# A change to a kernel

A Trainium2 kernel in Tile for eight cores. Each change is traced through the code before it is run; then its result is given, and at the end why.

## The inputs

From the reference program:

~~~python
D_MODEL = 1024
BATCH = 1
SEQ = 512
DEPTH = 1
CTX_LEN = 256
GRID_W = 64
HG_HEADS = 8
HG_DK = 128
HG_DV = 128
HG_WK = HG_HEADS * HG_DK
HG_WV = HG_HEADS * HG_DV
HG_CHUNK = 32
RT_HEADS = 8
RT_DK = D_MODEL // RT_HEADS
RT_DV = 2 * D_MODEL // RT_HEADS
RT_WK = RT_HEADS * RT_DK
RT_WV = RT_HEADS * RT_DV
RT_CHUNK = 64
ROPE_BASE = 10000.0
D_FF = ((8 * D_MODEL // 3 + 255) // 256) * 256
EPS = 1e-6
GN_EPS = 1e-5
_SPLIT_SIZES = (HG_WK, HG_WK, HG_WK, HG_WV, HG_WV, RT_WK, RT_WK, RT_WV, RT_WV, D_MODEL, D_MODEL)
D_IN = sum(_SPLIT_SIZES)
_SPLIT_POINTS = tuple(int(v) for v in np.cumsum(_SPLIT_SIZES)[:-1])
kernel_name = "hybrid_hgrn2_retention_dit_block"
_drawn_inputs = setup_float32
def setup_float32(seed: int = 0) -> dict:
    key = jax.random.key(0)
    ks = jax.random.split(key, 24)
    f32 = jnp.float32
    def nrm(k, shape, scale):
        return jax.random.normal(k, shape, f32) * scale
    gamma = 1.0 - 2.0 ** (-5.0 - jnp.arange(RT_HEADS, dtype=f32))
    theta0 = jnp.log(gamma) - jnp.log1p(-gamma)
    return {
        "x": nrm(ks[0], (BATCH, SEQ, D_MODEL), 1.0),
        "c": nrm(ks[1], (BATCH, D_MODEL), 1.0),
        "ctx": nrm(ks[2], (BATCH, CTX_LEN, D_MODEL), 1.0),
        "c_ctx": nrm(ks[3], (D_MODEL,), 1.0),
        "w_mod": nrm(ks[4], (DEPTH, D_MODEL, 6 * D_MODEL), 0.5 * D_MODEL ** -0.5),
        "b_mod": nrm(ks[5], (DEPTH, 6 * D_MODEL), 0.02),
        "norm1_w": 1.0 + nrm(ks[6], (DEPTH, D_MODEL), 0.02),
        "norm2_w": 1.0 + nrm(ks[7], (DEPTH, D_MODEL), 0.02),
        "w_in": nrm(ks[8], (DEPTH, D_MODEL, D_IN), D_MODEL ** -0.5),
        "hg_lb_fwd": nrm(ks[9], (DEPTH + 1, HG_WK), 0.1),
        "hg_lb_bwd": nrm(ks[10], (DEPTH + 1, HG_WK), 0.1),
        "hg_norm_w": 1.0 + nrm(ks[11], (DEPTH, HG_WV), 0.02),
        "rt_theta_fwd": theta0 + nrm(ks[12], (DEPTH, RT_HEADS), 0.1),
        "rt_theta_bwd": theta0 + nrm(ks[13], (DEPTH, RT_HEADS), 0.1),
        "w_proj_hgrn": nrm(ks[14], (DEPTH, HG_WV, D_MODEL), HG_WV ** -0.5),
        "w_proj_ret": nrm(ks[15], (DEPTH, RT_WV, D_MODEL), RT_WV ** -0.5),
        "w_out": nrm(ks[16], (DEPTH, D_MODEL, D_MODEL), D_MODEL ** -0.5),
        "w_ffn_gate": nrm(ks[17], (DEPTH, D_MODEL, D_FF), D_MODEL ** -0.5),
        "w_ffn_up": nrm(ks[18], (DEPTH, D_MODEL, D_FF), D_MODEL ** -0.5),
        "w_ffn_down": nrm(ks[19], (DEPTH, D_FF, D_MODEL), D_FF ** -0.5),
        "final_norm_w": 1.0 + nrm(ks[20], (D_MODEL,), 0.02),
    }
def setup_float32(seed=0):
    import zlib
    import numpy as np
    out = dict(_drawn_inputs(seed))
    spreads = {}
    factors = {'norm1_w': 8.0,
     'norm2_w': 8.0,
     'hg_lb_fwd': 8.0,
     'hg_lb_bwd': 8.0,
     'hg_norm_w': 8.0,
     'final_norm_w': 2.949}
    for name, (base, spread) in spreads.items():
        noise = np.random.default_rng([zlib.crc32(name.encode()), seed]).standard_normal(out[name].shape)
        drawn = base * np.exp(spread * noise) if base else spread * noise
        out[name] = __import__('jax').numpy.asarray(drawn.astype(out[name].dtype))
    for name, factor in factors.items():
        out[name] = (out[name] * factor).astype(out[name].dtype)
    return out
def setup_inputs():
    return {k: jnp.asarray(v).astype(jnp.bfloat16) for k, v in setup_float32(0).items()}
~~~

## The kernel

This version passes the check below. Parts that the changes do not touch are left out, as marked.

~~~python
import numpy as np
import ml_dtypes
import concourse.bass as bass
from concourse import mybir
from concourse.libnrt import PhysicalAddress, get_dma_mask_from_physical, logical_to_physical_core_id
BF = mybir.dt.bfloat16
F32 = mybir.dt.float32
U8 = mybir.dt.uint8
ACT = mybir.ActivationFunctionType
ALU = mybir.AluOpType
GROUPS = [list(range(8))]
D = 1024
L = 512
LC = 256
DFF = 2816
EPS = 1e-6
GN_EPS = 1e-5
CH = ("core_a", "core_b", "hbm")
def input_shard_spec():
    return {
        "x": (None, CH, None),
        "ctx": (None, CH, None),
        "c": (None, CH),
        "c_ctx": (CH,),
        "w_mod": (None, CH, None),
        "hg_lb_fwd": (None, CH),
        "hg_lb_bwd": (None, CH),
        "hg_norm_w": (None, CH),
        "rt_theta_fwd": (None, CH),
# ... lines 30 to 33 left out
def _consts():
# ... lines 35 to 46 left out
    for fn in (np.cos, np.sin):
        v = fn(ang).T
        row = np.concatenate([v[0:32, 0::64], np.ones((32, 8), np.float32)])
        cl = np.concatenate([np.ones((32, 64), np.float32), v[32:64, 0:64]])
        tab = np.concatenate([row, cl], axis=1)
        tabs.append(np.concatenate([tab, tab]))
    rope = np.concatenate(tabs + [rot], axis=1).astype(bf)
    return rope
def _to_root(arm):
    def phys(r):
        return logical_to_physical_core_id(arm.logical - arm.logical % 8 + r, arm.node_id_4, trn_type="TRN2")
    root = phys(0)
    masks = [get_dma_mask_from_physical(phys(r), root) for r in range(8)]
    rank = arm.logical % 8
    return rank, masks[rank], PhysicalAddress.from_phys(root, node_id=arm.node_id_4), sum(bin(m).count("1") for m in masks[1:])
def kernel(tc, ins, outs):
    nc = tc.nc
# ... lines 64 to 66 left out
    pid = nc.sync.partition_id()
    dma = nc.sync.dma_start
    V, S, P, T = nc.vector, nc.scalar, nc.gpsimd, nc.tensor
    w_in, w_mod, b_mod = ins["w_in"], ins["w_mod"], ins["b_mod"]
    def after(a, b):
        tc.add_manual_dep(
            a.ins, b.ins.name,
            mybir.DependencyInfo(mybir.DependencyClass.Sync, mybir.DependencyReason.DATA), reason="order",
        )
    cp = tc.sbuf_pool(name="const", bufs=1)
    wp = tc.sbuf_pool(name="weights", bufs=1)
    psA = tc.psum_pool(name="psA", bufs=1)
    with cp as cp, wp as wp, psA as ps:
        def mm(name="mm"):
            return ps.tile([128, 512], F32, name=name, tag="mm", bufs=3)
        def scp(name="sc"):
            return ps.tile([128, 512], F32, name=name, tag="sc", bufs=2)
        s1 = tc.sbuf_pool(name="stage1", bufs=1)
        s1p = s1.__enter__()
        win = s1p.tile([128, 8, 1664], BF, name="win")
        hT = s1p.tile([128, 8, 768], BF, name="hT")
        rope = s1p.tile([128, 2, 512], BF, name="rope")
        wm2 = s1p.tile([128, 4096], BF, name="wm2")
        dst = s1p.tile([128, 896], F32, name="dst")
        dc1 = s1p.tile([128, 640], F32, name="dc1")
        wpa = wp.tile([128, 8, D], BF, name="wpa")
        wpb = wp.tile([128, 16, D], BF, name="wpb")
        wo = wp.tile([128, 8, D], BF, name="wo")
        wg = wp.tile([128, 8, 352], BF, name="wg")
        wu = wp.tile([128, 8, 352], BF, name="wu")
        sA = tc.sbuf_pool(name="stageA", bufs=1)
        sAp = sA.__enter__()
        order_a = tc.manual_schedule(
            engines={
                mybir.EngineType.SP, mybir.EngineType.Activation, mybir.EngineType.DVE, mybir.EngineType.Pool,
                mybir.EngineType.PE,
            }
        )
        order_a.__enter__()
        xr = cp.tile([96, D], BF, name="xr")
        ct = cp.tile([128, 2], BF, name="ct")
        ident = cp.tile([128, 128], BF, name="ident")
        wm1 = sAp.tile([128, 2048], BF, name="wm1")
        rows = cp.tile([60, 128], BF, name="rows")
        fnr = cp.tile([17, 128], BF, name="fnr")
        thr = cp.tile([1, 2], BF, name="thr")
        sdma, pdma = nc.scalar.dma_start, nc.gpsimd.dma_start
        onesf = cp.tile([128, 256], F32, name="onesf")
        epsc = cp.tile([128, 2], F32, name="epsc")
        ones = cp.tile([128, 128], BF, name="ones")
        zer = sAp.tile([128, 512], BF, name="zer")
        P.memset(epsc[:, 0:1], EPS)
        P.memset(epsc[:, 1:2], GN_EPS)
        iou = sAp.tile([128, 128], mybir.dt.int32, name="iou")
        ios = sAp.tile([128, 128], mybir.dt.int32, name="ios")
        P.iota(iou[:], [[1, 128]], base=0, channel_multiplier=0)
        P.iota(ios[:], [[0, 128]], base=0, channel_multiplier=1)
        pdma(out=thr[:, 0:1], in_=ins["rt_theta_fwd"][:, :])
        pdma(out=thr[:, 1:2], in_=ins["rt_theta_bwd"][:, :])
        pdma(out=rows[56:58, :], in_=ins["hg_lb_fwd"][:, :])
        pdma(out=rows[58:60, :], in_=ins["hg_lb_bwd"][:, :])
        sdma(out=ct[:, 0:1], in_=ins["c"][0, :].rearrange("(p o) -> p o", o=1))
        sdma(out=ct[:, 1:2], in_=ins["c_ctx"][:].rearrange("(p o) -> p o", o=1))
        S.preload_act_table_set("natural_log_exp_and_others")
        npm = sAp.tile([128, 2, 128], F32, name="npm")
        n0 = sAp.tile([128, 896], F32, name="n0")
        dc2 = sAp.tile([128, 640], F32, name="dc2")
        ev1 = sAp.tile([128, 9, 32], F32, name="ev1")
        KP = ((0, 2), (2, 5), (5, 8))
        xall = [sAp.tile([128, 8, b - a, 64], BF, name=f"xall{a}") for a, b in KP]
        call = cp.tile([128, 8, 8, 32], BF, name="call")
        cc1 = tc.collective(
            replica_groups=GROUPS, shared_outs=[ev1[:, 0:8, :]] + [t[:] for t in xall] + [call[:]], sems=5
        )
        cc = cc1.__enter__()
        dma(out=xr[0:64, :], in_=ins["x"][0, :, :])
        dma(out=xr[64:96, :], in_=ins["ctx"][0, :, :])
        dma(out=rows[0:48, :], in_=b_mod[0, :].rearrange("(r c) -> r c", c=128))
        dma(out=wm1[:], in_=w_mod[0, :, 0:2048])
        dma(out=rows[48:56, :], in_=ins["norm1_w"][0, :].rearrange("(r c) -> r c", c=128))
        ctm = cp.tile([128, 2], F32, name="ctm")
        P.tensor_scalar(ctm[:], ct[:], -80.0, None, ALU.max)
        P.iota(n0[:], [[1, 896]], base=-384, channel_multiplier=-1, allow_small_or_imprecise_dtypes=True)
        P.tensor_scalar(npm[:, 0, :], n0[:, 384:512], 0.0, None, ALU.max)
        P.tensor_scalar(npm[:, 1, :], n0[:, 384:512], 0.0, None, ALU.min)
        V.memset(zer[:], 0.0)
        V.memset(ones[:], 1.0)
        V.memset(onesf[:], 1.0)
        wrm = ps.tile([128, 512], F32, name="wrm", tag="o", bufs=3)
        for q in range(9):
            T.matmul(wrm[:], zer[:, 0:128], zer[:], start=True, stop=True)
        offs = dict(hq=0, hff=1024, hfb=2048, hi=3072, hg=4096, rq=5120, rk=6144, rv=7168, rg=9216, gab=11264)
        order = ["hff", "hfb", "hq", "hi", "rv", "rk", "rq", "hg", "rg", "gab"]
        col = {}
# ... lines 161 to 164 left out
        def load_win(n, k0=0, k1=8):
            w = 256 if n in ("rv", "rg", "gab") else 128
            return dma(
                out=win[:, k0:k1, col[n] : col[n] + w],
                in_=w_in[0, 128 * k0 : 128 * k1, bass.ds(pid * w + offs[n], w)].rearrange("(k p) c -> p k c", p=128),
            )
        load_win("hff", 0, 6)
        load_win("hfb", 0, 2)
        scc = cp.tile([128, 2], BF, name="scc")
        dmy = cp.tile([128, 1], F32, name="dmy")
        ssq = cp.tile([96, 1], F32, name="ssq")
        rst = cp.tile([96, 1], F32, name="rst")
        xn = sAp.tile([96, D], BF, name="xn")
        sg1 = cp.tile([128, 2], F32, name="sg1")
        ssb = cp.tile([96, 1], F32, name="ssb")
        sqt = sAp.tile([96, 320], BF, name="sqt")
        V.tensor_tensor(iou[:], iou[:], ios[:], ALU.bitwise_xor)
        V.tensor_scalar(ident[:], iou[:], 0.0, None, ALU.is_equal)
        V.scalar_tensor_tensor(
            xn[:, 0:704], xr[:, 0:704], 1.0, xr[:, 0:704], ALU.mult, ALU.mult, accum_out=ssq[:]
        )
        S.activation(sqt[:], xr[:, 704:1024], ACT.Square, accum_out=ssb[:])
        S.activation(ssb[:], ssb[:], ACT.Identity, scale=1.0 / D, bias=epsc[0:96, 0:1])
        S.activation(sg1[:], ctm[:], ACT.Exp, scale=-1.0)
        S.activation(rst[:], ssq[:], ACT.Ln, scale=1.0 / D, bias=ssb[:, 0:1])
        S.activation(rst[:], rst[:], ACT.Exp, scale=-0.5)
        S.activation(sg1[:], sg1[:], ACT.Ln, bias=onesf[:, 0:1])
        S.activation(sg1[:], sg1[:], ACT.Exp, scale=-1.0)
        for h in range(2):
            V.tensor_scalar(xn[:, 512 * h : 512 * h + 512], xr[:, 512 * h : 512 * h + 512], rst[:, 0:1], None, ALU.mult)
        P.tensor_tensor(scc[:], ct[:], sg1[:], ALU.mult)
        xsx = sAp.tile([128, 8, 64], BF, name="xsx")
        xsc = sAp.tile([128, 8, 32], BF, name="xsc")
        ms = cp.tile([128, 32], F32, name="ms")
        m1 = scp("m1")
        tps = []
        for hf in range(4):
            tp = ps.tile([128, 2, 96], BF, name="tp", tag="mm" if hf < 3 else "o", bufs=3)
            tps.append(tp)
            for k in range(2):
                kq = 2 * hf + k
                T.transpose(tp[:, k, :], xn[:, 128 * kq : 128 * kq + 128], ident[0:96, 0:96])
        for q in range(16):
            T.matmul(m1[:, 2 * q : 2 * q + 2], wm1[:, 128 * q : 128 * q + 128], scc[:], start=True, stop=True)
        V.tensor_copy(xsx[:, 0:2, :], tps[0][:, :, 0:64])
        V.tensor_copy(xsx[:, 2:4, :], tps[1][:, :, 0:64])
        V.tensor_copy(xsx[:, 4:6, :], tps[2][:, :, 0:64])
        V.tensor_copy(xsx[:, 6:8, :], tps[3][:, :, 0:64])
        msi = V.tensor_copy(ms[:], m1[:, 0:32])
        thp = scp("thp")
        cols = cp.tile([128, 60], F32, name="cols")
        T.matmul(thp[:, 0:2], ones[0:1, :], thr[:], start=True, stop=True)
        rpt = ps.tile([128, 60], BF, name="rpt", tag="sc", bufs=2)
        T.transpose(rpt[:], rows[:], ident[0:60, 0:60])
        V.tensor_copy(cols[:], rpt[:])
        bsl = ev1[:, 8, :].rearrange("p (s k v) -> p s k v", s=2, v=2)
        V.tensor_copy(bsl[:, 0], cols[:, 0:8].unsqueeze(2).to_broadcast([128, 8, 2]))
        V.tensor_scalar(bsl[:, 1], cols[:, 8:16].unsqueeze(2).to_broadcast([128, 8, 2]), 1.0, None, ALU.add)
        xoT = cp.tile([128, 8, 64], F32, name="xoT")
        tpo = ps.tile([128, 8, 64], BF, name="tpo", tag="o", bufs=3)
        for k in range(8):
            T.transpose(tpo[:, k, :], xr[0:64, 128 * k : 128 * k + 128], ident[0:64, 0:64])
        ho = cp.tile([128, 2], F32, name="ho")
        lg = cp.tile([128, 2], F32, name="lg")
        lab = cp.tile([128, 2], F32, name="lab")
        S.activation(lab[:], thp[:, 0:2], ACT.Abs)
        S.activation(lab[:], lab[:], ACT.Exp, scale=-1.0)
        S.activation(lab[:], lab[:], ACT.Ln, bias=onesf[:, 0:1])
        V.tensor_scalar(lg[:], thp[:, 0:2], 0.0, None, ALU.min)
        S.preload_act_table_set("exp_and_others")
        V.tensor_tensor(lg[:], lg[:], lab[:], ALU.subtract)
        bias2 = cp.tile([128, 2], F32, name="bias2")
        V.tensor_scalar(bias2[:, 0:1], lg[:, 0:1], 512.0, None, ALU.mult)
        V.tensor_scalar(bias2[:, 1:2], lg[:, 1:2], 256.0, None, ALU.mult)
        nlgb = cp.tile([128, 1], F32, name="nlgb")
        V.tensor_scalar(nlgb[:], lg[:, 1:2], -1.0, None, ALU.mult)
        for hf in range(4):
            V.tensor_copy(xsc[:, 2 * hf : 2 * hf + 2, :], tps[hf][:, :, 64:96])
        wrm = ps.tile([128, 512], F32, name="wrm", tag="o", bufs=3)
        for q in range(3):
            T.matmul(wrm[:], zer[:, 0:128], zer[:], start=True, stop=True)
        for q in range(4):
            T.matmul(wrm[:], zer[:, 0:128], zer[:], start=True, stop=True)
        S.activation(dc1[:], n0[:, 0:640], ACT.Exp, scale=lg[:, 0:1], bias=bias2[:, 0:1])
        S.activation(dc2[:], n0[:, 0:640], ACT.Exp, scale=nlgb[:, 0:1], bias=bias2[:, 1:2])
        dlb = cp.tile([128, 2], F32, name="dlb")
        lbv = cols[:, 56:60].rearrange("p (d a) -> p d a", a=2)
        V.tensor_tensor(dlb[:], lbv[:, :, 1], lbv[:, :, 0], ALU.subtract)
        tho = cp.tile([128, 2], F32, name="tho")
        S.activation(tho[:], dlb[:], ACT.Tanh, scale=0.5)
        S.activation(npm[:, 0, :], npm[:, 0, :], ACT.Exp, scale=lg[:, 0:1])
        S.activation(npm[:, 1, :], npm[:, 1, :], ACT.Exp, scale=nlgb[:, 0:1])
        S.activation(dst[:, 512:896], n0[:, 512:896], ACT.Exp, scale=lg[:, 0:1])
        S.activation(dst[:, 0:384], n0[:, 0:384], ACT.Exp, scale=nlgb[:, 0:1])
        S.copy(xoT[:], tpo[:])
        incs = []
        for h in range(3):
            incs.append(cc.remote_dma_broadcast_einops(
                xall[h][:].rearrange("p r k t -> p r (k t)"),
                xsx[:, KP[h][0] : KP[h][1], :].rearrange("p k t -> p (k t)"),
                remote_sem=cc.sems[1 + h], repeat="R p f -> S p R f",
            ))
            if h == 0:
                inc_m = cc.remote_dma_broadcast_einops(ev1[:, 0:8, :], ms[:], remote_sem=cc.sems[0], repeat="R p f -> S p R f")
        inc_c = cc.remote_dma_broadcast_einops(
            call[:].rearrange("p r k t -> p r (k t)"), xsc[:].rearrange("p k t -> p (k t)"),
            remote_sem=cc.sems[4], repeat="R p f -> S p R f",
        )
        masks = cp.tile([128, 7, 128], U8, name="masks")
        for lev in range(7):
            P.tensor_scalar(masks[:, lev, :], iou[:], float(1 << lev), None, ALU.is_ge)
        cc.wait_inc(cc.sems[0], inc_m, acquire=[ev1[:, 0:8, :]])
        for h in range(3):
            cc.wait_inc(cc.sems[1 + h], incs[h], acquire=[xall[h][:]])
        cc.wait_inc(cc.sems[4], inc_c, acquire=[call[:]])
        cc1.__exit__(None, None, None)
        after(load_win("hff", 6, 8), msi)
        load_win("hfb", 2, 8)
        load_win("hq")
        ropt = cp.tile([128, 272], BF, name="ropt")
        rot = ropt[:, 144:272]
        dma(out=ropt[:], in_=roped[:])
        load_win("rk")
        load_win("rq")
        for n in ("hi", "rv"):
            load_win(n)
        dma(out=fnr[0:8, :], in_=ins["final_norm_w"][:].rearrange("(r c) -> r c", c=128))
        dma(out=fnr[8:16, :], in_=ins["norm2_w"][0, :].rearrange("(r c) -> r c", c=128))
        dma(out=fnr[16:17, :], in_=ins["hg_norm_w"][:, :])
        m1s = cp.tile([128, 2, 8, 2], F32, name="m1s")
        V.tensor_reduce(
            m1s[:].rearrange("p s k v -> p (s k v)"), ev1[:].rearrange("p r c -> p c r"),
            mybir.AxisListType.X, ALU.add,
        )
        sh1 = m1s[:, 0, :, :]
        a1 = cp.tile([128, 8, 2], F32, name="a1")
        V.tensor_tensor(a1[:], m1s[:, 1, :, :], cols[:, 48:56].unsqueeze(2).to_broadcast([128, 8, 2]), ALU.mult)
        def affine(k, v):
            t0, t1 = (0, 512) if v == 0 else (512, 768)
            dest = hT[:, k, t0:t1].rearrange("p (r t) -> p r t", r=8)
            if v == 0:
                h = 0 if k < 2 else (1 if k < 5 else 2)
                src = xall[h][:, :, k - KP[h][0], :]
            else:
                src = call[:, :, k, :]
            return (P if v == 1 and k >= 4 else V).tensor_scalar(
                dest, src, a1[:, k, v : v + 1], sh1[:, k, v : v + 1], ALU.mult, ALU.add,
            )
# ... lines 313 to 316 left out
        nho = cp.tile([128, 2], F32, name="nho")
        omho = cp.tile([128, 2], F32, name="omho")
# ... lines 319 to 321 left out
        order_a.__exit__(None, None, None)
        order_b = tc.manual_schedule(engines={mybir.EngineType.SP})
        order_b.__enter__()
        for n in ("hg", "rg", "gab"):
            load_win(n)
        dma(out=wm2[:], in_=w_mod[0, :, 2048:6144])
        for tl, nm, n, st in ((wpb, "w_proj_ret", 16, 4), (wpa, "w_proj_hgrn", 8, 4), (wo, "w_out", 8, 4)):
            src = ins[nm][0].rearrange("(k p) c -> p k c", p=128)
            for k in range(0, n, st):
                dma(out=tl[:, k : k + st, :], in_=src[:, k : k + st, :])
        dg = dst[:, 384:512]
        P.tensor_tensor(dg, npm[:, 0, :], npm[:, 1, :], ALU.mult)
        P.tensor_tensor(dg, dg, ident[:], ALU.add)
        P.tensor_tensor(dc1[:], dc1[:], dc2[:], ALU.add)
        sA.__exit__(None, None, None)
        sM = tc.sbuf_pool(name="stageM", bufs=1, reuse_waits="tile")
        s1p = sM.__enter__()
        def proj_T(n, off, t0, t1, dest):
            for k in range(8):
                T.matmul(dest, win[:, k, col[n] + off : col[n] + off + 128], hT[:, k, t0:t1], start=(k == 0), stop=(k == 7))
        tf = s1p.tile([128, 2, 512], F32, name="tf")
        kk_ = s1p.tile([128, 2, 512], BF, name="kk")
        qq = s1p.tile([128, 2, 512], BF, name="qq")
        qb = s1p.tile([128, 512], BF, name="qb")
# ... lines 346 to 351 left out
        for d_ in range(2):
            sg = s1p.tile([128, 512], F32, name="sg", tag="f32s", bufs=3)
# ... lines 354 to 371 left out
        def zig(tile_, dsz, B, t0, n):
            a = tile_[:]
            pitch = a.ap[0]
            nb = n // (2 * B)
            return bass.AP(a.tensor, a.offset + t0, [list(pitch), [2 * B, nb], [B + dsz, 2], [1, B]])
        adg = s1p.tile([128, 4, 128], BF, name="adg")
        aof = s1p.tile([128, 4, 128], BF, name="aof")
        ao2 = s1p.tile([128, 4, 256], BF, name="ao2")
        vh = s1p.tile([128, 6, 128], BF, name="vh")
        vr = s1p.tile([128, 6, 256], BF, name="vr")
        vs = cp.tile([128, 6], F32, name="vs")
        kcx = s1p.tile([128, 2, 256], BF, name="kcx")
        rkc = s1p.tile([128, 256], BF, name="rkc")
        R = {}
        gates = []
        def f_zc():
            zc = mm("zc")
            for d_, n in enumerate(("hff", "hfb")):
                proj_T(n, 0, 512, 768, zc[:, 256 * d_ : 256 * d_ + 256])
            sgc = s1p.tile([128, 2, 256], F32, name="sgc")
            S.activation(sgc[:].rearrange("p d t -> p (d t)"), zc[:], ACT.Tanh, scale=-0.5)
            R["sgc"] = sgc
        def f_scan():
            sgc = R["sgc"]
            fcx = s1p.tile([128, 2, 256], F32, name="fcx")
            kc = s1p.tile([128, 2, 256], F32, name="kc")
            gcx = s1p.tile([128, 2, 256], F32, name="gcx")
# ... lines 399 to 408 left out
            def f():
                vp = mm("vp")
                for k in range(8):
                    T.matmul(
                        vp[:, 0:384], hT[:, k, 128 * i : 128 * i + 128], win[:, k, col["hi"] : col["hi"] + 384],
                        start=(k == 0), stop=(k == 7),
                    )
                S.copy(vh[:, i, :], vp[:, 0:128])
                S.activation(vr[:, i, :], vp[:, 128:384], ACT.Copy, accum_out=vs[:, i : i + 1])
                V.tensor_scalar(vs[:, i : i + 1], vs[:, i : i + 1], -1.0 / 256, None, ALU.mult)
                V.tensor_scalar(vr[:, i, :], vr[:, i, :], vs[:, i : i + 1], None, ALU.add)
            return f
        def f_rope(n, scl):
            def f():
                pr = mm("pr")
                proj_T(n, 0, 0, 512, pr[:])
                raw = s1p.tile([128, 512], BF, name="raw", tag="bfs", bufs=5)
                S.activation(raw[:], pr[:], ACT.Copy, scale=scl)
                R["raw" + n] = raw
            return f
        def f_rot(n):
            def f():
                raw = R["raw" + n]
                pr2 = scp("pr2")
                T.matmul(pr2[:], rot, raw[:], start=True, stop=True)
                t1 = s1p.tile([128, 512], BF, name="rt1", tag="bfs", bufs=5)
                t2 = s1p.tile([128, 512], BF, name="rt2", tag="bfs", bufs=5)
                V.tensor_tensor(t1[:], raw[:], rope[:, 0, :], ALU.mult)
                V.tensor_tensor(t2[:], pr2[:], rope[:, 1, :], ALU.mult)
                r = s1p.tile([128, 512], BF, name="r" + n)
                V.tensor_tensor(r[:], t1[:], t2[:], ALU.add)
                R[n] = r
            return f
        def f_rkc():
            pk = mm("pk")
            proj_T("rk", 0, 512, 768, pk[:, 0:256])
            S.copy(rkc[:], pk[:, 0:256])
        def f_gate(n, off):
            def f():
                pg = mm("pg")
                proj_T(n, off, 0, 512, pg[:])
                g = s1p.tile([128, 512], BF, name="g", bufs=3)
                S.activation(g[:], pg[:], ACT.Silu)
                gates.append(g)
            return f
        orr = []
        def f_ret(i):
            def f():
                if not orr:
                    orr.extend(ps.tile([128, 512], F32, name="or", tag="o", bufs=3) for _ in range(2))
                pss = mm("pss")
                lhs = R["rk"][:, 128 * i : 128 * i + 128] if i < 4 else rkc[:, 128 * (i - 4) : 128 * (i - 4) + 128]
                T.matmul(pss[:], lhs, R["rq"][:], start=True, stop=True)
                at = s1p.tile([128, 512], BF, name="at", tag="bfs", bufs=5)
                dm = dst[:, 384 - 128 * i : 896 - 128 * i] if i < 4 else dc1[:, 128 - 128 * (i - 4) : 640 - 128 * (i - 4)]
                V.tensor_tensor(at[:], pss[:], dm, ALU.mult)
                R["at", i] = at
            return f
        def f_av(i):
            def f():
                for j in range(2):
                    T.matmul(
                        orr[j][:], vr[:, i, 128 * j : 128 * j + 128], R["at", i][:], start=(i == 0), stop=(i == 5)
                    )
            return f
        ms2 = cp.tile([128, 32], F32, name="ms2")
        fnc = cp.tile([128, 17], F32, name="fnc")
        hgf = fnc[:, 16:17]
        def f_fn():
            fnp = ps.tile([128, 17], BF, name="fnp", tag="sc", bufs=2)
            T.transpose(fnp[:], fnr[:], ident[0:17, 0:17])
            V.tensor_copy(fnc[:], fnp[:])
        def f_m2():
            m2 = scp("m2")
            for q in range(32):
                T.matmul(m2[:, q : q + 1], wm2[:, 128 * q : 128 * q + 128], scc[:, 0:1], start=True, stop=True)
            V.tensor_copy(ms2[:], m2[:, 0:32])
        fill = [
# ... lines 487 to 489 left out
        ]
        pd = scp("pd")
        for i in range(4):
            sl = slice(128 * i, 128 * i + 128)
            T.matmul(pd[:, sl], kk_[:, 0, sl], qb[:, sl], start=True, stop=False)
            T.matmul(pd[:, sl], kk_[:, 1, sl], qb[:, sl], start=False, stop=True)
        S.copy(adg[:].rearrange("p i t -> p (i t)"), pd[:])
        oh = ps.tile([128, 512], F32, name="oh", tag="o", bufs=3)
        tcur, tn = tf, 512
        for lev in range(9):
            B = 1 << lev
            pbs = []
            if B <= 64:
                pb = scp("pb")
                pbs.append(pb)
                pbv = pb[:].rearrange("p (j h i) -> p h j i", h=2, i=B)
                for i in range(4):
                    j0, j1 = 128 * i // (2 * B), 128 * (i + 1) // (2 * B)
                    for h in range(2):
                        qv = qq[:, h, :].rearrange("p (j h i) -> p h j i", h=2, i=B)
                        T.matmul(
                            pbv[:, h, j0:j1, :], kk_[:, 1 - h, 128 * i : 128 * i + 128], qv[:, h, j0:j1, :],
                            start=True, stop=True, skip_group_check=True,
                        )
            elif B == 128:
                pb = scp("pb")
                pbs.append(pb)
                for i in range(4):
                    h = i % 2
                    j = i ^ 1
                    T.matmul(
                        pb[:, 128 * i : 128 * i + 128], kk_[:, h, 128 * i : 128 * i + 128],
                        qq[:, 1 - h, 128 * j : 128 * j + 128], start=True, stop=True,
                    )
                S.copy(aof[:].rearrange("p i t -> p (i t)"), pb[:])
            else:
                for h in range(2):
                    pb = scp("pb")
                    for i in range(2):
                        T.matmul(
                            pb[:, 256 * i : 256 * i + 256], kk_[:, h, 256 * h + 128 * i : 256 * h + 128 * i + 128],
                            qq[:, 1 - h, 256 - 256 * h : 512 - 256 * h], start=True, stop=True,
                        )
                    S.copy(ao2[:, 2 * h : 2 * h + 2, :].rearrange("p i t -> p (i t)"), pb[:])
# ... lines 534 to 539 left out
            qz = zig(qq, 512, B, 0, 512)
            if lev < 8:
                V.tensor_tensor(kz, kz, tk, ALU.mult)
            (P if B >= 8 else V).tensor_tensor(qz, qz, tq, ALU.mult)
            if lev < 8:
                tnew = s1p.tile([128, 2, nb], F32, name=f"t{lev}")
# ... lines 546 to 548 left out
            if B <= 64:
                V.copy_predicated(
                    adg[:], masks[:, lev, :].unsqueeze(1).to_broadcast([128, 4, 128]),
                    pbs[0][:].rearrange("p (i t) -> p i t", i=4),
                )
            for f in fill[lev]:
                f()
        f_v(5)()
# ... lines 557 to 559 left out
        actx = s1p.tile([128, 2, 512], BF, name="actx")
        for i in range(2):
            pc = scp("pc")
            sl = slice(128 * i, 128 * i + 128)
            T.matmul(pc[:], kcx[:, 0, sl], qq[:, 1, :], start=True, stop=False)
            T.matmul(pc[:], kcx[:, 1, sl], qq[:, 0, :], start=False, stop=True)
            S.copy(actx[:, i, :], pc[:])
        f_av(4)()
        f_av(5)()
        for i in range(4):
            T.matmul(oh[:, 128 * i : 128 * i + 128], vh[:, i, :], adg[:, i, :], start=(i == 0), stop=False, skip_group_check=True)
        for i in range(4):
            j = i ^ 1
            T.matmul(oh[:, 128 * j : 128 * j + 128], vh[:, i, :], aof[:, i, :], start=False, stop=False, skip_group_check=True)
        for i in range(4):
            c_ = 256 if i < 2 else 0
            T.matmul(oh[:, c_ : c_ + 256], vh[:, i, :], ao2[:, i, :], start=False, stop=False, skip_group_check=True)
        for i in range(2):
            T.matmul(oh[:], vh[:, 4 + i, :], actx[:, i, :], start=False, stop=(i == 1), skip_group_check=True)
        ysend = cp.tile([128, 8, 3, 64], BF, name="ysend")
        gsend = cp.tile([128, 8, 2, 64], BF, name="gsend")
        def v8(ap):
            return ap.rearrange("p (s t) -> p s t", s=8)
        def f_sq(o):
            sq = s1p.tile([128, 512], BF, name="sq", tag="bfs", bufs=5)
            S.activation(sq[:], o[:], ACT.Square)
            return sq
        def f_pn(sqs):
            pn = mm("pn")
            for q_, sq in enumerate(sqs):
                T.matmul(pn[:], ones[:], sq[:], start=(q_ == 0), stop=(q_ == len(sqs) - 1))
            return pn
        def f_rr(grp, pn):
            n = 128 if grp == 0 else 256
            rr = s1p.tile([128, 512], BF, name="rr", bufs=2)
            S.activation(rr[:], pn[:], ACT.Abs_reciprocal_sqrt, bias=epsc[:, grp : grp + 1], scale=1.0 / n)
            return rr
        def f_y(o, rr, q_):
            y = s1p.tile([128, 512], BF, name="y", bufs=3)
            V.scalar_tensor_tensor(y[:], o[:], hgf if q_ == 0 else 1.0, rr[:], ALU.mult, ALU.mult)
            return y
        def f_send(y, q_):
            R["ylast"] = V.tensor_tensor(ysend[:, :, q_, :], v8(y[:]), v8(gates[q_][:]), ALU.mult)
# ... lines 603 to 608 left out
        def gate_mm(k0, k1):
            for k in range(k0, k1):
                T.matmul(
                    pg[:], win[:, k, col["rg"] + 128 : col["rg"] + 256], hT[:, k, 0:512], start=(k == 0), stop=(k == 7)
                )
# ... lines 614 to 617 left out
        g2 = s1p.tile([128, 512], BF, name="g", bufs=3)
# ... lines 619 to 628 left out
        ev2 = cp.tile([128, 8, 32], F32, name="ev2")
        yall = cp.tile([128, 8, 3, 64], BF, name="yall")
        gall = cp.tile([128, 8, 2, 64], BF, name="gall")
# ... lines 632 to 648 left out
        dm2 = cp.tile([128, 1], F32, name="dm2")
# ... lines 650 to 653 left out
        with s2 as sp:
            wd = [sp.tile([128, 8 if j < 2 else 6, D], BF, name=f"wd{j}") for j in range(3)]
            wsrc = ins["w_ffn_down"][0].rearrange("(r q) c -> q r c", q=352)
            def load_wd(j, r0, r1, c0=0, c1=D):
                return dma(out=wd[j][:, r0:r1, c0:c1], in_=wsrc[128 * j : 128 * j + 128, r0:r1, c0:c1])
            def load_wl(g0, g1):
                qs = [
                    dma(
                        out=wd[2][:, g, :],
                        in_=ins["w_ffn_down"][0].rearrange("(r q) c -> r q c", q=352)[:, 256 + 16 * g : 272 + 16 * g, :],
                    )
                    for g in range(g0, g1)
                ]
                return qs[0]
            def op_(name):
                return ps.tile([128, 512], F32, name=name, tag="o", bufs=3)
            def acc4(dest, w, kn, rhs, c0):
                r = None
                for c in range(4):
                    for k in range(kn):
                        q = T.matmul(
                            dest[:, 64 * c : 64 * c + 64], w[:, k, 128 * (c0 + c) : 128 * (c0 + c) + 128], rhs(k),
                            start=(k == 0), stop=(k == kn - 1),
                        )
                        r = r or q
                return r
            def c4(t):
                return t[:, 0:256].rearrange("p (c t) -> p c t", c=4)
            u1 = sp.tile([128, 8, 64], F32, name="u1")
            u2 = sp.tile([128, 8, 64], F32, name="u2")
            mg = [sp.tile([128, 4, 64], BF, name=f"mg{h}") for h in range(2)]
            after(dma(out=wg[:], in_=ins["w_ffn_gate"][0].rearrange("(k p) c -> p k c", p=128)), R["ylast"])
            wud = dma(out=wu[:], in_=ins["w_ffn_up"][0].rearrange("(k p) c -> p k c", p=128))
            after(wud, R["glast"])
            gav, gbv = (gall[:, 4 * g_ : 4 * g_ + 4].rearrange("p r j t -> p (r j) t") for g_ in range(2))
# ... lines 689 to 695 left out
            md2 = cp.tile([128, 4, 8], F32, name="md2")
            md2f = md2[:].rearrange("p s k -> p (s k)")
            V.tensor_reduce(md2f, ev2[:].rearrange("p r c -> p c r"), mybir.AxisListType.X, ALU.add)
            V.tensor_tensor(md2f, md2f, cols[:, 16:48], ALU.add)
            a2 = cp.tile([128, 8], F32, name="a2")
            V.scalar_tensor_tensor(a2[:], md2[:, 2, :], 1.0, fnc[:, 8:16], ALU.add, ALU.mult)
            g1h = cp.tile([128, 8], F32, name="g1h")
            V.tensor_scalar(g1h[:], md2[:, 0, :], 0.5, None, ALU.mult)
            g1a = cp.tile([128, 8], F32, name="g1a")
            V.tensor_tensor(g1a[:], g1h[:], a2[:], ALU.mult)
            sh2 = cp.tile([128, 8], BF, name="sh2")
            V.tensor_copy(sh2[:], md2[:, 1, :])
            xoa = sp.tile([128, 8, 64], F32, name="xoa")
# ... lines 709 to 721 left out
            for h in range(2):
                for c in range(8):
                    for k in range(4):
                        T.matmul(
                            pxs[c // 2][:, 64 * (c % 2) : 64 * (c % 2) + 64], wo[:, 4 * h + k, 128 * c : 128 * c + 128],
                            mg[h][:, k, :], start=(h == 0 and k == 0 and c % 2 == 0), stop=(h == 1 and k == 3),
                            skip_group_check=True,
                        )
            x1 = sp.tile([128, 8, 64], F32, name="x1")
            HP = ((0, 1), (1, 3), (3, 5), (5, 8))
            hpc = [0, 1, 1, 2, 2, 3, 3, 3]
            h2 = [sp.tile([128, b - a, 64], BF, name=f"h2{a}") for a, b in HP]
            def pxc(c):
                return pxs[c // 2][:, 64 * (c % 2) : 64 * (c % 2) + 64]
# ... lines 736 to 739 left out
            for c in range(8):
                V.scalar_tensor_tensor(x1[:, c, :], pxc(c), g1h[:, c : c + 1], xoT[:, c, :], ALU.mult, ALU.add)
            bp = scp("bp")
            for g_, w in enumerate((wg, wu)):
                for j in range(3):
# ... lines 745 to 750 left out
            bgu = sp.tile([128, 6], F32, name="bgu")
# ... lines 752 to 754 left out
            sq2 = sp.tile([128, 8, 64], BF, name="sq2")
            pq = scp("pq")
            for h in range(2):
                S.activation(sq2[:, 4 * h : 4 * h + 4, :], x1[:, 4 * h : 4 * h + 4, :], ACT.Square)
            r2 = sp.tile([128, 64], F32, name="r2")
            h2all = [sp.tile([128, 8, b - a, 64], BF, name=f"h2all{a}") for a, b in HP]
            r2all = sp.tile([128, 8, 64], F32, name="r2all")
            cc4 = tc.collective(replica_groups=GROUPS, shared_outs=[t[:] for t in h2all] + [r2all[:]], sems=5)
            with cc4 as cc:
# ... lines 764 to 769 left out
                for h in range(2):
                    cc.wait_inc(cc.sems[h], incs[h], acquire=[h2all[h][:]])
                order_p = tc.manual_schedule(engines={mybir.EngineType.PE})
                order_p.__enter__()
                pgt0, put0 = mm("pgt"), op_("put")
                firstg = None
                def gu0(h):
                    r = None
                    for g_ in range(2):
                        for k in range(*HP[h]):
                            q = T.matmul(
                                (pgt0, put0)[g_][:].rearrange("p (r t) -> p r t", r=8), (wg, wu)[g_][:, k, 0:128],
                                h2all[h][:, :, k - HP[h][0], :], start=(k == 0), stop=(k == 7),
                            )
                            r = r or q
                    return r
                firstg = gu0(0)
                gu0(1)
                for c in range(8):
                    T.matmul(pq[:, 0:64], ones[:], sq2[:, c, :], start=(c == 0), stop=(c == 7))
                order_p.__exit__(None, None, None)
                r2i = S.activation(r2[:], pq[:, 0:64], ACT.Abs_reciprocal_sqrt, bias=epsc[:, 0:1], scale=1.0 / D)
                dm3 = cp.tile([128, 1], F32, name="dm3")
# ... lines 793 to 801 left out
            hlast, sll, utl = [], [], []
            order_g = tc.manual_schedule(engines={mybir.EngineType.DVE})
            order_g.__enter__()
            actall = [sp.tile([128, 8 if j < 2 else 6, 64], BF, name=f"actall{j}") for j in range(3)]
            hsend = [sp.tile([128, 8, 64], BF, name=f"hsend{j}") for j in range(3)]
            for j in range(3):
# ... lines 808 to 810 left out
                else:
                    pgt, put = mm("pgt"), op_("put")
                    putb = scp("putb") if j == 2 else None
                    for dest, w, r0, r1 in (
                        ((pgt, wg, 0, 8), (put, wu, 0, 8)) if j == 1 else ((pgt, wg, 0, 8), (put, wu, 0, 4), (putb, wu, 4, 8))
# ... lines 816 to 822 left out
                gt = sp.tile([128, 512], F32, name="gt", bufs=2)
                ut = sp.tile([128, 512], BF, name="ut", bufs=2)
                sl_ = sp.tile([128, 512], BF, name="slu", bufs=2)
# ... lines 826 to 837 left out
            dm4 = cp.tile([128, 1], F32, name="dm4")
# ... lines 839 to 858 left out
            def pfc(c):
                return pfs[c // 2][:, 64 * (c % 2) : 64 * (c % 2) + 64]
            for j in range(3):
                for c in range(8):
                    nr = 8 if j < 2 else 6
                    for r in range(nr):
                        T.matmul(
                            pfc(c), wd[j][:, r, 128 * c : 128 * c + 128], actall[j][:, r, :],
                            start=(j == 0 and r == 0 and c % 2 == 0), stop=(j == 2 and r == nr - 1), skip_group_check=True,
                        )
            po = [ps.tile([64, 512], BF, name=f"po{h}", tag="sc", bufs=2) for h in range(2)]
            pr3 = mm("pr3")
            x2 = [sp.tile([128, 2, 64], F32, name=f"x2_{q}") for q in range(4)]
            x2f = [sp.tile([128, 2, 64], BF, name=f"x2f_{q}") for q in range(4)]
            sq3 = [sp.tile([128, 2, 64], BF, name=f"sq3_{q}") for q in range(4)]
            x2t = sp.tile([128, 2, 64], F32, name="x2t")
            def f_x2(q):
                for c in (2 * q, 2 * q + 1):
                    V.scalar_tensor_tensor(
                        x2[q][:, c % 2, :], pfc(c), md2[:, 3, c : c + 1], x1[:, c, :], ALU.mult, ALU.add
                    )
            def f_x2f(e, q):
                e.tensor_tensor(
                    x2f[q][:], x2[q][:], fnc[:, 2 * q : 2 * q + 2].unsqueeze(2).to_broadcast([128, 2, 64]), ALU.mult
                )
            def f_ss(q):
                for c in (2 * q, 2 * q + 1):
                    T.matmul(pr3[0:64, 0:1], sq3[q][:, c % 2, :], ones[:, 0:1], start=(c == 0), stop=(c == 7))
            def f_tr(q):
                for c in (2 * q, 2 * q + 1):
                    T.transpose(po[c // 4][:, 128 * (c % 4) : 128 * (c % 4) + 128], x2f[q][:, c % 2, :], ident[:])
            order_t = tc.manual_schedule(
                engines={mybir.EngineType.DVE, mybir.EngineType.Activation, mybir.EngineType.PE}
# ... lines 892 to 914 left out
            r3 = sp.tile([64, 1], F32, name="r3")
            S.activation(r3[:], pr3[0:64, 0:1], ACT.Abs_reciprocal_sqrt, bias=epsc[0:64, 0:1], scale=1.0 / D)
            of = [sp.tile([64, 512], BF, name=f"of{h}") for h in range(2)]
# ... lines 918 to 941 left out
~~~

## The check

Each version is built for the chip and then run in the instruction-level simulator with its race detector on. The run must end, and the outputs must be finite and agree with the reference within bounds. A version can fail by a data race, a semaphore race, a deadlock, NaN or inf, wrong values, a read of memory that it has not written, or a refusal by the build. The simulator fills memory that was never written with NaN and refuses most reads of bytes that still belong to an earlier tile. Tile gives a tile its slot at its first write; tiles of one tag take their slots in the order in which the code first writes them, while other ready work may be reordered; a deadlock over slots is found when the kernel is built. The race detector takes semaphore waits and drains, with what follows from them, as order. Queue order serves between TensorE's matmuls and transposes, except in the row-tile case below; on another engine it does not order a compute instruction's write after an earlier compute instruction's read, whatever the distance. It also counts as data races, when nothing orders them, two engines on one PSUM bank and 32-partition quadrant, reads included; two matmuls from different row tiles of one tiling mode into one bank and quadrant; and two Pool instructions in which different Q7 cores both read or both write the same 16 partitions, the cores being counted from each operand's start partition. A wait on an engine's compute instruction covers its earlier compute instructions. Most reads of SBUF or PSUM bytes last written under another tensor's name are refused, padding included.

## Change 1, to the kernel above

~~~diff
--- before.py
+++ after.py
@@ -96,6 +96,20 @@
         wu = wp.tile([128, 8, 352], BF, name="wu")
         sA = tc.sbuf_pool(name="stageA", bufs=1)
         sAp = sA.__enter__()
+        wm1 = sAp.tile([128, 2048], BF, name="wm1")
+        zer = sAp.tile([128, 512], BF, name="zer")
+        ev1 = sAp.tile([128, 9, 32], F32, name="ev1")
+        xn = sAp.tile([96, D], BF, name="xn")
+        sqt = sAp.tile([96, 320], BF, name="sqt")
+        xsx = sAp.tile([128, 8, 64], BF, name="xsx")
+        xsc = sAp.tile([128, 8, 32], BF, name="xsc")
+        KP = ((0, 2), (2, 5), (5, 8))
+        xall = [sAp.tile([128, 8, b - a, 64], BF, name=f"xall{a}") for a, b in KP]
+        n0 = sAp.tile([128, 896], F32, name="n0")
+        dc2 = sAp.tile([128, 640], F32, name="dc2")
+        npm = sAp.tile([128, 2, 128], F32, name="npm")
+        iou = sAp.tile([128, 128], mybir.dt.int32, name="iou")
+        ios = sAp.tile([128, 128], mybir.dt.int32, name="ios")
         order_a = tc.manual_schedule(
             engines={
                 mybir.EngineType.SP, mybir.EngineType.Activation, mybir.EngineType.DVE, mybir.EngineType.Pool,
@@ -106,7 +120,6 @@
         xr = cp.tile([96, D], BF, name="xr")
         ct = cp.tile([128, 2], BF, name="ct")
         ident = cp.tile([128, 128], BF, name="ident")
-        wm1 = sAp.tile([128, 2048], BF, name="wm1")
         rows = cp.tile([60, 128], BF, name="rows")
         fnr = cp.tile([17, 128], BF, name="fnr")
         thr = cp.tile([1, 2], BF, name="thr")
@@ -114,26 +127,17 @@
         onesf = cp.tile([128, 256], F32, name="onesf")
         epsc = cp.tile([128, 2], F32, name="epsc")
         ones = cp.tile([128, 128], BF, name="ones")
-        zer = sAp.tile([128, 512], BF, name="zer")
         P.memset(epsc[:, 0:1], EPS)
         P.memset(epsc[:, 1:2], GN_EPS)
-        iou = sAp.tile([128, 128], mybir.dt.int32, name="iou")
-        ios = sAp.tile([128, 128], mybir.dt.int32, name="ios")
         P.iota(iou[:], [[1, 128]], base=0, channel_multiplier=0)
         P.iota(ios[:], [[0, 128]], base=0, channel_multiplier=1)
+        pdma(out=ct[:, 1:2], in_=ins["c_ctx"][:].rearrange("(p o) -> p o", o=1))
         pdma(out=thr[:, 0:1], in_=ins["rt_theta_fwd"][:, :])
         pdma(out=thr[:, 1:2], in_=ins["rt_theta_bwd"][:, :])
-        pdma(out=rows[56:58, :], in_=ins["hg_lb_fwd"][:, :])
-        pdma(out=rows[58:60, :], in_=ins["hg_lb_bwd"][:, :])
         sdma(out=ct[:, 0:1], in_=ins["c"][0, :].rearrange("(p o) -> p o", o=1))
-        sdma(out=ct[:, 1:2], in_=ins["c_ctx"][:].rearrange("(p o) -> p o", o=1))
         S.preload_act_table_set("natural_log_exp_and_others")
-        npm = sAp.tile([128, 2, 128], F32, name="npm")
-        n0 = sAp.tile([128, 896], F32, name="n0")
-        dc2 = sAp.tile([128, 640], F32, name="dc2")
-        ev1 = sAp.tile([128, 9, 32], F32, name="ev1")
-        KP = ((0, 2), (2, 5), (5, 8))
-        xall = [sAp.tile([128, 8, b - a, 64], BF, name=f"xall{a}") for a, b in KP]
+        sdma(out=rows[56:58, :], in_=ins["hg_lb_fwd"][:, :])
+        sdma(out=rows[58:60, :], in_=ins["hg_lb_bwd"][:, :])
         call = cp.tile([128, 8, 8, 32], BF, name="call")
         cc1 = tc.collective(
             replica_groups=GROUPS, shared_outs=[ev1[:, 0:8, :]] + [t[:] for t in xall] + [call[:]], sems=5
@@ -141,14 +145,11 @@
         cc = cc1.__enter__()
         dma(out=xr[0:64, :], in_=ins["x"][0, :, :])
         dma(out=xr[64:96, :], in_=ins["ctx"][0, :, :])
+        dma(out=wm1[:], in_=w_mod[0, :, 0:2048])
         dma(out=rows[0:48, :], in_=b_mod[0, :].rearrange("(r c) -> r c", c=128))
-        dma(out=wm1[:], in_=w_mod[0, :, 0:2048])
         dma(out=rows[48:56, :], in_=ins["norm1_w"][0, :].rearrange("(r c) -> r c", c=128))
         ctm = cp.tile([128, 2], F32, name="ctm")
-        P.tensor_scalar(ctm[:], ct[:], -80.0, None, ALU.max)
-        P.iota(n0[:], [[1, 896]], base=-384, channel_multiplier=-1, allow_small_or_imprecise_dtypes=True)
-        P.tensor_scalar(npm[:, 0, :], n0[:, 384:512], 0.0, None, ALU.max)
-        P.tensor_scalar(npm[:, 1, :], n0[:, 384:512], 0.0, None, ALU.min)
+        masks = cp.tile([128, 7, 128], U8, name="masks")
         V.memset(zer[:], 0.0)
         V.memset(ones[:], 1.0)
         V.memset(onesf[:], 1.0)
@@ -174,15 +175,19 @@
         dmy = cp.tile([128, 1], F32, name="dmy")
         ssq = cp.tile([96, 1], F32, name="ssq")
         rst = cp.tile([96, 1], F32, name="rst")
-        xn = sAp.tile([96, D], BF, name="xn")
+        V.tensor_tensor(iou[:], iou[:], ios[:], ALU.bitwise_xor)
+        V.tensor_scalar(ident[:], iou[:], 0.0, None, ALU.is_equal)
+        P.iota(n0[:], [[1, 896]], base=-384, channel_multiplier=-1, allow_small_or_imprecise_dtypes=True)
+        P.tensor_scalar(ctm[:], ct[:], -80.0, None, ALU.max)
+        for lev in range(0, 3):
+            P.tensor_scalar(masks[:, lev, :], iou[:], float(1 << lev), None, ALU.is_ge)
         sg1 = cp.tile([128, 2], F32, name="sg1")
         ssb = cp.tile([96, 1], F32, name="ssb")
-        sqt = sAp.tile([96, 320], BF, name="sqt")
-        V.tensor_tensor(iou[:], iou[:], ios[:], ALU.bitwise_xor)
-        V.tensor_scalar(ident[:], iou[:], 0.0, None, ALU.is_equal)
         V.scalar_tensor_tensor(
             xn[:, 0:704], xr[:, 0:704], 1.0, xr[:, 0:704], ALU.mult, ALU.mult, accum_out=ssq[:]
         )
+        V.tensor_scalar(npm[:, 0, :], n0[:, 384:512], 0.0, None, ALU.max)
+        V.tensor_scalar(npm[:, 1, :], n0[:, 384:512], 0.0, None, ALU.min)
         S.activation(sqt[:], xr[:, 704:1024], ACT.Square, accum_out=ssb[:])
         S.activation(ssb[:], ssb[:], ACT.Identity, scale=1.0 / D, bias=epsc[0:96, 0:1])
         S.activation(sg1[:], ctm[:], ACT.Exp, scale=-1.0)
@@ -193,9 +198,11 @@
         for h in range(2):
             V.tensor_scalar(xn[:, 512 * h : 512 * h + 512], xr[:, 512 * h : 512 * h + 512], rst[:, 0:1], None, ALU.mult)
         P.tensor_tensor(scc[:], ct[:], sg1[:], ALU.mult)
-        xsx = sAp.tile([128, 8, 64], BF, name="xsx")
-        xsc = sAp.tile([128, 8, 32], BF, name="xsc")
         ms = cp.tile([128, 32], F32, name="ms")
+        thp = ps.tile([128, 512], F32, name="thp", tag="o", bufs=3)
+        T.matmul(thp[:, 0:2], ones[0:1, :], thr[:], start=True, stop=True)
+        lg = cp.tile([128, 2], F32, name="lg")
+        V.tensor_scalar(lg[:], thp[:, 0:2], 0.0, None, ALU.min)
         m1 = scp("m1")
         tps = []
         for hf in range(4):
@@ -204,19 +211,17 @@
             for k in range(2):
                 kq = 2 * hf + k
                 T.transpose(tp[:, k, :], xn[:, 128 * kq : 128 * kq + 128], ident[0:96, 0:96])
+        rpt = ps.tile([128, 60], BF, name="rpt", tag="sc", bufs=2)
+        T.transpose(rpt[:], rows[:], ident[0:60, 0:60])
         for q in range(16):
             T.matmul(m1[:, 2 * q : 2 * q + 2], wm1[:, 128 * q : 128 * q + 128], scc[:], start=True, stop=True)
         V.tensor_copy(xsx[:, 0:2, :], tps[0][:, :, 0:64])
         V.tensor_copy(xsx[:, 2:4, :], tps[1][:, :, 0:64])
         V.tensor_copy(xsx[:, 4:6, :], tps[2][:, :, 0:64])
         V.tensor_copy(xsx[:, 6:8, :], tps[3][:, :, 0:64])
+        cols = cp.tile([128, 60], F32, name="cols")
+        V.tensor_copy(cols[:], rpt[:])
         msi = V.tensor_copy(ms[:], m1[:, 0:32])
-        thp = scp("thp")
-        cols = cp.tile([128, 60], F32, name="cols")
-        T.matmul(thp[:, 0:2], ones[0:1, :], thr[:], start=True, stop=True)
-        rpt = ps.tile([128, 60], BF, name="rpt", tag="sc", bufs=2)
-        T.transpose(rpt[:], rows[:], ident[0:60, 0:60])
-        V.tensor_copy(cols[:], rpt[:])
         bsl = ev1[:, 8, :].rearrange("p (s k v) -> p s k v", s=2, v=2)
         V.tensor_copy(bsl[:, 0], cols[:, 0:8].unsqueeze(2).to_broadcast([128, 8, 2]))
         V.tensor_scalar(bsl[:, 1], cols[:, 8:16].unsqueeze(2).to_broadcast([128, 8, 2]), 1.0, None, ALU.add)
@@ -225,12 +230,10 @@
         for k in range(8):
             T.transpose(tpo[:, k, :], xr[0:64, 128 * k : 128 * k + 128], ident[0:64, 0:64])
         ho = cp.tile([128, 2], F32, name="ho")
-        lg = cp.tile([128, 2], F32, name="lg")
         lab = cp.tile([128, 2], F32, name="lab")
         S.activation(lab[:], thp[:, 0:2], ACT.Abs)
         S.activation(lab[:], lab[:], ACT.Exp, scale=-1.0)
         S.activation(lab[:], lab[:], ACT.Ln, bias=onesf[:, 0:1])
-        V.tensor_scalar(lg[:], thp[:, 0:2], 0.0, None, ALU.min)
         S.preload_act_table_set("exp_and_others")
         V.tensor_tensor(lg[:], lg[:], lab[:], ALU.subtract)
         bias2 = cp.tile([128, 2], F32, name="bias2")
@@ -266,12 +269,13 @@
             ))
             if h == 0:
                 inc_m = cc.remote_dma_broadcast_einops(ev1[:, 0:8, :], ms[:], remote_sem=cc.sems[0], repeat="R p f -> S p R f")
+        for lev in range(3, 5):
+            P.tensor_scalar(masks[:, lev, :], iou[:], float(1 << lev), None, ALU.is_ge)
         inc_c = cc.remote_dma_broadcast_einops(
             call[:].rearrange("p r k t -> p r (k t)"), xsc[:].rearrange("p k t -> p (k t)"),
             remote_sem=cc.sems[4], repeat="R p f -> S p R f",
         )
-        masks = cp.tile([128, 7, 128], U8, name="masks")
-        for lev in range(7):
+        for lev in range(5, 7):
             P.tensor_scalar(masks[:, lev, :], iou[:], float(1 << lev), None, ALU.is_ge)
         cc.wait_inc(cc.sems[0], inc_m, acquire=[ev1[:, 0:8, :]])
         for h in range(3):
~~~

### Trace

1. Hunks, in order.
   - The `sAp` tiles (`wm1`, `zer`, `ev1`, `xn`, `sqt`, `xsx`, `xsc`, `xall*`, `n0`, `dc2`, `npm`, `iou`, `ios`) are all declared before `order_a`, with the same shapes.
   - `ct[:, 1:2]` goes to the Pool queue. `rows[56:58]` and `rows[58:60]` go to the Activation queue, after the table preload.
   - `wm1` is loaded ahead of `rows[0:48]` on SP. `masks` is declared early.
   - Pool's `n0` iota and `ctm` move later, and mask levels 0 to 2 follow them. The two `npm` clamps move from Pool to Vector.
   - `thp` moves from tag `sc` to tag `o`, with its matmul before the `tps` transposes. `lg`'s `min` moves up.
   - The `rpt` transpose comes before the `m1` matmuls, and the `cols` copy comes before `msi`.
   - Mask levels 3 and 4 go between the sends; levels 5 and 6 follow the last send.

2. Names. `KP` is bound before `xall` uses it. `masks` is bound before the level 0 loop. `lg` and `thp` are each bound once, before their first use. `cols` is bound before `bsl`. `ctm` is bound in the previous hunk. No name is used unbound.

3. Tile declarations. A slot is given at first write, so a moved `tile()` call alone orders nothing. Shapes, dtypes and the pool are unchanged, so stageA's sum is unchanged. If the layout follows declaration order, offsets change: `wm1` 0 to 4096, `zer` to 5120, `ev1` to 6272, `xn` to 8320, `sqt` to 8960, `xsx` to 9984. Could a stageM tile now land on a stageA tile still in use? Under that layout `tf` (4096 B), `kk_` (2048), `qq` (2048) and `qb` (1024) cover bytes 0 to 9216, reaching into `xsx`, the source of three broadcasts. The pool is opened with `reuse_waits="tile"`, and Tile's release of a tile depends on all of its accessors, the sends included. The reverse wait cannot arise: the last stageA users printed are `dg` from `npm` and `dc1 + dc2`, and neither reads a stageM tile. There is no cycle.

4. Shared outputs. `ev1[:, 0:8, :]`, the three `xall` and `call` are still handed to `tc.collective` with 5 semaphores. All cores run one program, so a moved offset moves alike on each. The `wait_inc` calls keep their pairs: `sems[0]` with `inc_m`, `sems[1 + h]` with `incs[h]`, `sems[4]` with `inc_c`. The send order is unchanged.

5. `ct`. Column 0 comes by the Activation queue and column 1 by Pool, two bytes per partition each, disjoint. The Trainium skill says different DMAs are not ordered with one another; no order is needed here between these two DMAs, whose bytes are disjoint. `ctm` and `scc` read both columns, and Tile waits on both DMAs. Neither DMA casts: `ct` is BF and so are the inputs.

6. `rows`. Writers cover 0:48 and 48:56 (SP) and 56:58 and 58:60 (Activation), 60 partitions in all. `T.transpose(rpt[:], rows[:], ...)` now precedes the 16 `m1` matmuls. Could PE's wait for `rows` close a loop? The SP rows DMAs precede `after(load_win("hff", 6, 8), msi)` on SP, and the Activation DMAs stand before every `S.activation`. None needs PE, so no loop forms.

7. Tag `sc`, 2 slots. First writes are now `rpt`, then `m1`, although `scp("m1")` is called first. Slots follow first write, and two tiles fit two slots. `rpt` is read by the `cols` copy and `m1` by `msi`; both are Vector copies that precede later `sc` users. Formerly three tiles shared two slots, so the pressure falls.

8. Tag `o`, 3 slots. PE order of first writes:
   - `wrm`: 9 matmuls, slot 0.
   - `thp`: slot 1.
   - `tps[3]`: slot 2.
   - `tpo`: needs a free slot. `wrm` has no reader and ends after its ninth matmul, so slot 0 serves.
   - second `wrm`: needs `thp` or `tps[3]` gone. `thp` ends with `V.tensor_scalar(lg...)` and `S.activation(lab[:], thp..., ACT.Abs)`; `tps[3]` ends with the `xsc` copy for `hf == 3`.
   
   Does `Abs` depend on the second `wrm`? Activation runs `sqt`, `ssb`, `sg1`, `rst` and the rest, then `Abs`; none reads anything PE writes after `thp`. The `xsc` copies come after Vector's `lg`, `bias2` and `nlgb`, which need only `lab`. Either slot comes free, and the tag does not lock.

9. Start of the `thp` chain. Its matmul waits for `ones` (Vector memset) and `thr` (Pool DMAs), both early. Vector's `lg` min stands after the `xn` scaling and waits for `thp`. PE's transposes wait for `xn`, which is earlier on Vector. So Vector waits on PE, and PE on earlier Vector work only.

10. `thp`'s bank. Vector reads it for `lg` and ScalarE for `lab`, the same bank and quadrants, where the Trainium skill's PSUM page counts even two reads as a collision. Tile serializes any same-bank pair of two engines within a tensor; `Abs` now follows the `min`, the reverse of before. Vector's `min` does not need `Abs`; the subtraction that does comes later. This closes. On row tiles, the matmuls and transposes into these banks have operands starting at partition 0, so all use the first row tile.

11. `npm` and `n0`. Pool's iota writes all 896 columns of `n0`. Vector then reads 384:512 and writes both `npm` halves, `max` and `min` with 0.0 as before, fp32 in SBUF and legal there. ScalarE's `Exp` over `npm` comes later, so Tile's RAW waits cover it. Pool's iota needs nothing from Vector, so Vector's wait resolves. Vector's `accum_out` read of `ssq` is not disturbed.

12. Masks. Ranges 0:3, 3:5 and 5:7 give levels 0 to 6, each once, with thresholds 1, 2, 4, 8, 16, 32 and 64, as before. Level 0 reads `iou` after Vector's XOR: the XOR is traced before it, so the read is synchronised, and it gets XORed data. That Vector XOR waits only on Pool's two early iotas. Pool's level 0 comes before `scc` and delays it, no more. All Pool operands here start at partition 0, so each Q7 core keeps to its own 16 partitions. Levels 3 and 4 between sends touch no send source or semaphore.

13. Values. `lg` is still min(theta, 0) minus `lab`; `cols`, `ms`, `ctm` and `scc` have the same formulas and inputs. `bsl` is written from `cols` after the copy, so `ev1`'s ninth row is defined before the reduction.

14. Weighing. No fault was found. The riskiest new access is the `thp` tile in tag `o`, read by two engines and holding a slot that later PE work may want. It is closed by Tile's same-bank ordering and by `Abs` and `min` depending on nothing later on PE. Next is the moved stageA layout, closed by `reuse_waits="tile"` with releases over all accessors. The forecast is that the version should pass.

Verdict before the run: it passes the check (chance of passing: 90 in 100).

### Result

The version passed the check.

## Why change 1 passed

A near version read memory that it had not written, or went out of bounds:

~~~text
concourse.bass_interp.WorkerFailure: Worker process crashed during simulation: 1 (exit code 1), 2 (exit code 1), 3 (exit code 1), 4 (exit code 1), 5 (exit code 1), 6 (exit code 1), 7 (exit code 1), 8 (exit code 1)
Worker 1 raised RuntimeError: Attempt to read data for sbuf tensor n0_149 (id: 31) accessed memory that's uninitialized
(The other workers' errors are in this exception's `raised`, and on stderr.)
~~~

From that version to this one (the hunks that bear on the fault; 6 others are left out):

~~~diff
--- before.py
+++ after.py
@@ -172,13 +176,17 @@
         ssq = cp.tile([96, 1], F32, name="ssq")
         rst = cp.tile([96, 1], F32, name="rst")
-        xn = sAp.tile([96, D], BF, name="xn")
+        V.tensor_tensor(iou[:], iou[:], ios[:], ALU.bitwise_xor)
+        V.tensor_scalar(ident[:], iou[:], 0.0, None, ALU.is_equal)
+        P.iota(n0[:], [[1, 896]], base=-384, channel_multiplier=-1, allow_small_or_imprecise_dtypes=True)
+        P.tensor_scalar(ctm[:], ct[:], -80.0, None, ALU.max)
+        for lev in range(0, 3):
+            P.tensor_scalar(masks[:, lev, :], iou[:], float(1 << lev), None, ALU.is_ge)
         sg1 = cp.tile([128, 2], F32, name="sg1")
         ssb = cp.tile([96, 1], F32, name="ssb")
-        sqt = sAp.tile([96, 320], BF, name="sqt")
-        V.tensor_tensor(iou[:], iou[:], ios[:], ALU.bitwise_xor)
-        V.tensor_scalar(ident[:], iou[:], 0.0, None, ALU.is_equal)
         V.scalar_tensor_tensor(
             xn[:, 0:704], xr[:, 0:704], 1.0, xr[:, 0:704], ALU.mult, ALU.mult, accum_out=ssq[:]
         )
+        V.tensor_scalar(npm[:, 0, :], n0[:, 384:512], 0.0, None, ALU.max)
+        V.tensor_scalar(npm[:, 1, :], n0[:, 384:512], 0.0, None, ALU.min)
         S.activation(sqt[:], xr[:, 704:1024], ACT.Square, accum_out=ssb[:])
         S.activation(ssb[:], ssb[:], ACT.Identity, scale=1.0 / D, bias=epsc[0:96, 0:1])
@@ -264,13 +270,11 @@
             if h == 0:
                 inc_m = cc.remote_dma_broadcast_einops(ev1[:, 0:8, :], ms[:], remote_sem=cc.sems[0], repeat="R p f -> S p R f")
+        for lev in range(3, 5):
+            P.tensor_scalar(masks[:, lev, :], iou[:], float(1 << lev), None, ALU.is_ge)
         inc_c = cc.remote_dma_broadcast_einops(
             call[:].rearrange("p r k t -> p r (k t)"), xsc[:].rearrange("p k t -> p (k t)"),
             remote_sem=cc.sems[4], repeat="R p f -> S p R f",
         )
-        P.iota(n0[:], [[1, 896]], base=-384, channel_multiplier=-1, allow_small_or_imprecise_dtypes=True)
-        P.tensor_scalar(npm[:, 0, :], n0[:, 384:512], 0.0, None, ALU.max)
-        P.tensor_scalar(npm[:, 1, :], n0[:, 384:512], 0.0, None, ALU.min)
-        masks = cp.tile([128, 7, 128], U8, name="masks")
-        for lev in range(7):
+        for lev in range(5, 7):
             P.tensor_scalar(masks[:, lev, :], iou[:], float(1 << lev), None, ALU.is_ge)
         cc.wait_inc(cc.sems[0], inc_m, acquire=[ev1[:, 0:8, :]])
~~~

The easiest place to break was `n0`. ScalarE reads it directly in `S.activation(dc1[:], n0[:, 0:640], ...)`, in the one for `dc2` and in the two for `dst`.

In the near version `P.iota(n0[:], [[1, 896]], ...)` stood after `inc_c`, later in the code than all four reads. Tile derives a read-after-write wait only for a write traced before the read, so the later iota gave those reads no producer to wait for. That rule comes from the language's dependency tracking. The check's rule that unwritten memory may not be read produces "sbuf tensor n0_149 ... uninitialized", raised as `RuntimeError` by worker 1. The message names the tensor, not the instruction. The reader is likely `dc1`, the first in code order.

In the passing version the same iota stands right after `ident` is formed, ahead of Vector's two `npm` clamps and the four activations. It writes all 896 columns, so every slice read has a traced producer. The clamps moved with it: near, they too followed ScalarE's in-place `Exp` on `npm`. The kernel before change 1 was protected the same way, with iota and clamps on Pool before the Vector memsets.

Mask levels 3 and 4 may stay among the sends, and levels 5 and 6 after the last one, since no printed reader of them comes earlier.

On a chip. No chip run of this version is shown, and a pass in the simulator leaves that open.

The trace in hindsight. Step 11 decided it, but only in part: it orders the iota before the `npm` clamps and never lists the `dc1`, `dc2` and `dst` reads, where the near version failed. Step 14 ranks `thp` riskiest instead.

False words:
- Step 8, "which need only `lab`": the `lg` subtraction also reads `lg` from the `min` on `thp`.
- Step 9, "PE on earlier Vector work only": PE also waits for `thr` (Pool DMAs), `wm1` (an SP DMA) and `scc` (Pool).
- Step 11, "`accum_out` read of `ssq`": Vector writes `ssq`; ScalarE's `Ln` reads it.

Step 3 guessed at layout by declaration order; its bytes recount correctly. The run settles, for build and simulator, the `thp` slot, its bank order and stageM reuse.

To carry over. When a producer is moved later among collective sends, list every reader of its tile on every engine and check that the write still precedes each in code order; Tile makes no read wait for a write traced after it.
